# A change to a kernel

A Trainium2 kernel in Tile. Each change is traced through the code before it is run; then its result is given, and at the end why.

## The inputs

From the reference program:

~~~python
D_MODEL = 2048
BATCH = 1
SEQ = 256
DEPTH = 1
N_META = 16
HEAD_DIM = 64
RWKV_HEADS = 16
RWKV_WIDTH = RWKV_HEADS * HEAD_DIM
FOX_HEADS = 16
FOX_WIDTH = FOX_HEADS * HEAD_DIM
DECAY_LORA = 96
AAA_LORA = 96
GATE_LORA = 256
D_FF = -(-8 * D_MODEL // (3 * 256)) * 256
Q_BLOCK = 128
RMS_EPS = 1e-6
GN_EPS = 64e-5
ATTN_SCALE = HEAD_DIM ** -0.5
RWKV_SPLITS = (RWKV_WIDTH, 2 * RWKV_WIDTH, 3 * RWKV_WIDTH,
               3 * RWKV_WIDTH + DECAY_LORA, 3 * RWKV_WIDTH + DECAY_LORA + AAA_LORA)
RWKV_COLS = 3 * RWKV_WIDTH + DECAY_LORA + AAA_LORA + GATE_LORA
FOX_SPLITS = (FOX_WIDTH, 2 * FOX_WIDTH, 3 * FOX_WIDTH)
FOX_COLS = 3 * FOX_WIDTH + FOX_HEADS
N_IN = RWKV_COLS + FOX_COLS + 2 * D_MODEL
kernel_name = 'hybrid_rwkv7_fox_meta_gated_block'
F32 = jnp.float32
_drawn_inputs = setup_inputs
def setup_inputs(seed: int = 0) -> dict:
    key = jax.random.key(seed)
    ks = jax.random.split(key, 24)
    nrm = lambda k, shape, scale: jax.random.normal(k, shape, F32) * scale
    Dp = DEPTH
    return {
        'x': nrm(ks[0], (BATCH, SEQ, D_MODEL), 1.0),
        'meta_tokens': nrm(ks[1], (N_META, D_MODEL), 1.0),
        'norm1_g': 1.0 + nrm(ks[2], (Dp, D_MODEL), 0.05),
        'w_in': nrm(ks[3], (Dp, D_MODEL, N_IN), D_MODEL ** -0.5),
        'rwkv_mu': jax.random.uniform(ks[4], (Dp, RWKV_COLS), F32, 0.0, 1.0),
        'rwkv_w0': jax.random.uniform(ks[5], (Dp, RWKV_WIDTH), F32, -5.0, -1.0),
        'rwkv_w2': nrm(ks[6], (Dp, DECAY_LORA, RWKV_WIDTH), 0.5 * DECAY_LORA ** -0.5),
        'rwkv_a0': nrm(ks[7], (Dp, RWKV_WIDTH), 0.1),
        'rwkv_a2': nrm(ks[8], (Dp, AAA_LORA, RWKV_WIDTH), 0.5 * AAA_LORA ** -0.5),
        'rwkv_g2': nrm(ks[9], (Dp, GATE_LORA, RWKV_WIDTH), GATE_LORA ** -0.5),
        'rwkv_k_k': 0.85 + nrm(ks[10], (Dp, RWKV_WIDTH), 0.05),
        'rwkv_k_a': 1.0 + nrm(ks[11], (Dp, RWKV_WIDTH), 0.05),
        'rwkv_r_k': nrm(ks[12], (Dp, RWKV_HEADS, HEAD_DIM), 0.1),
        'rwkv_gn_w': 1.0 + nrm(ks[13], (Dp, RWKV_WIDTH), 0.05),
        'rwkv_gn_b': nrm(ks[14], (Dp, RWKV_WIDTH), 0.01),
        'fox_q_norm_g': 1.0 + nrm(ks[15], (Dp, HEAD_DIM), 0.05),
        'fox_k_norm_g': 1.0 + nrm(ks[16], (Dp, HEAD_DIM), 0.05),
        'fox_f_bias': jax.random.uniform(ks[17], (Dp, FOX_HEADS), F32, 1.0, 4.0),
        'w_branch_a': nrm(ks[18], (Dp, RWKV_WIDTH, D_MODEL), RWKV_WIDTH ** -0.5),
        'w_branch_b': nrm(ks[19], (Dp, FOX_WIDTH, D_MODEL), FOX_WIDTH ** -0.5),
        'w_o': nrm(ks[20], (Dp, D_MODEL, D_MODEL), D_MODEL ** -0.5),
        'norm2_g': 1.0 + nrm(ks[21], (Dp, D_MODEL), 0.05),
        'w_gate_up': nrm(ks[22], (Dp, D_MODEL, 2 * D_FF), D_MODEL ** -0.5),
        'w_down': nrm(ks[23], (Dp, D_FF, D_MODEL), D_FF ** -0.5),
    }
def setup_inputs(seed=0):
    import zlib
    import numpy as np
    out = dict(_drawn_inputs(seed))
    spreads = {}
    factors = {'rwkv_w2': 6.449,
     'rwkv_a0': 4.238,
     'rwkv_k_k': 21.54,
     'rwkv_k_a': 3.464,
     'rwkv_gn_w': 3.502,
     'rwkv_gn_b': 28.693,
     'fox_q_norm_g': 7.979,
     'fox_k_norm_g': 5.95}
    for name, (base, spread) in spreads.items():
        noise = np.random.default_rng([zlib.crc32(name.encode()), seed]).standard_normal(out[name].shape)
        drawn = base * np.exp(spread * noise) if base else spread * noise
        out[name] = __import__('jax').numpy.asarray(drawn.astype(out[name].dtype))
    for name, factor in factors.items():
        out[name] = (out[name] * factor).astype(out[name].dtype)
    return out
~~~

## The kernel

This version passes the check below. Parts that the changes do not touch are left out, as marked.

~~~python
import math
from contextlib import ExitStack
import concourse.bass as bass
import concourse.tile as tile
from concourse import mybir
from concourse._compat import with_exitstack
from concourse.masks import make_identity
F32 = mybir.dt.float32
F32R = mybir.dt.float32r
I32 = mybir.dt.int32
AF = mybir.ActivationFunctionType
ALU = mybir.AluOpType
AX = mybir.AxisListType
PSUM = bass.MemoryType.PSUM
DRAM = bass.MemoryType.DRAM
P = 128
D = 2048
NMETA = 16
T = 256
L = NMETA + T
HD = 64
MR = HD + NMETA
W = 1024
DFF = 5632
RMS_EPS = 1e-6
GN_EPS = 64e-5
KAPPA = math.exp(-0.5)
NEG = -1.0e30
R1, R2 = 0.703952253, 2.38924456
ROOT = 0.375 * R1
KT = D // P
C_FOX = 3520
C_FL = 6592
C_GATE = 6608
COLS = {}
NCOL = 0
for _n, _k in (("n1", 16), ("mu", 24), ("mu_w", 1), ("mu_a", 1), ("mu_g", 2), ("w0", 8), ("a0", 8), ("k_k", 8),
               ("k_a", 8), ("r_k", 8), ("gn_w", 8), ("gn_b", 8), ("q_g", 1), ("k_g", 1), ("n2", 16)):
    COLS[_n] = NCOL
    NCOL += _k
NLO = 464
RAWB = 4
WB = 4
ZB = 6
MB = 4
EB = 8
GATEB = 3
PSM = 4
WCOLS = 4 * L
PLACE = (0, 16, 24)
APART = (1, 32, 32)
PLACE_T = (8, 16)
SHIFT = 96
LANES = 108
BETWEEN = 2
MIX = 0.47
FAST = list(range(4, 14))
SLOW = [i for i in range(22) if i not in FAST]
ORDER = [SLOW[:4] + [i for pair in zip(FAST, SLOW[4:] + FAST[-1:]) for i in pair],
         SLOW[:1] + [i for pair in zip(FAST, SLOW[1:]) for i in pair] + SLOW[11:]]
# ... lines 61 to 67 stand in the diff
HOP = 3050
SPREAD = 12000
PREP = 5200
LANE = 24000
GAP = 250
HOLD = 3500
LERP = 2800
BIAS = 30000
STEP = 1000
NORM = 6500
SUMS = 3500
X_V = 1900
X_SC = 1600
X_EXP = 1100
X_DIV = 2600
X_PT = 2000
X_PT0 = 4400
Y_SQ = 1400
N_SUM = 2000
N_FIRST = 1800
N_ROOT = 3600
Y_KK = 2900
Y_DECAY = 1400
Y_AB = 6000
Y_MAT = 2900
Y_NEXT = 5200
Y_BONUS = 1200
Y_TRBK = 1400
Y_TRV = 1100
Y_TR0 = 1600
Y_RHS = 1400
Y_U = 1400
Y_XT = 1400
Y_QT = 1200
Y_GN = 1400
FORGET = 14000
SCALES = 2500
@with_exitstack
def hybrid_block(ctx, tc, A, out, dbg=None):
    nc = tc.nc
    dbg = dbg or {}
    x = A["x"][0]
    w_in = A["w_in"][0]
    def dump(name, ap):
        if name in dbg:
            nc.sync.dma_start(dbg[name], ap)
    cp = ctx.enter_context(tc.tile_pool(name="cp", bufs=1))
    wp = ctx.enter_context(tc.tile_pool(name="wp", bufs=1))
    psm = ctx.enter_context(tc.tile_pool(name="psm", bufs=PSM, space=PSUM))
    psa = ctx.enter_context(tc.tile_pool(name="psa", bufs=8 - PSM, space=PSUM))
    dp = ctx.enter_context(tc.tile_pool(name="dp", bufs=1, space=DRAM))
    def main_ps(name):
        return psm.tile([P, 512], F32, tag="main", name=name)
    def aux_ps(name):
        return psa.tile([P, 512], F32, tag="aux", name=name)
    ident = cp.tile([P, P], F32, tag="ident", name="ident")
    make_identity(nc, ident)
    bones = cp.tile([P, P], F32R, tag="bones", name="bones")
    bsum = cp.tile([P, 2], F32, tag="bsum", name="bsum")
    nc.gpsimd.memset(bsum, 0.0)
    mup = cp.tile([P, P], F32, tag="mup", name="mup")
    cmask = cp.tile([P, P], F32, tag="cmask", name="cmask")
    nc.gpsimd.memset(cmask, 0.0)
    nc.gpsimd.affine_select(out=cmask, in_=cmask, compare_op=ALU.is_ge, fill=NEG, base=0,
                            pattern=[[-1, P]], channel_multiplier=1)
    for h in range(2):
        rows = slice(h * HD, (h + 1) * HD)
        nc.gpsimd.memset(bsum[rows, h:h + 1], 1.0)
        nc.gpsimd.memset(mup[rows, :], 1.0)
        for i, op in enumerate((ALU.is_gt, ALU.is_ge)):
            v = mup[rows, i * HD:(i + 1) * HD]
# ... lines 139 to 197 left out
    raw0 = wp.tile([P, 1024], F32, tag="raw", name="raw", bufs=RAWB)
# ... lines 199 to 209 left out
    def xsplit(i, m):
        k = 2 * i + m
        src, sc = (xs[i][:, m, :], vc("n1", k)) if k > 0 else (x0[:, :L], x0[:, L:])
        nc.scalar.activation(xh[:, k, :], src, AF.Copy, scale=sc)
        nc.vector.scalar_tensor_tensor(xl[:, k, :], src, sc, xh[:, k, :].bitcast(F32),
                                       op0=ALU.mult, op1=ALU.subtract)
    def squares(i):
        if i == 0:
            for m, src in enumerate((x0[:, :L], xs[0][:, 1, :])):
                nc.scalar.activation(xsum[:, m, :], src, AF.Square)
            return
        nc.scalar.activation(xs[i], xs[i], AF.Square)
        nc.vector.tensor_tensor(xsum, xsum, xs[i], op=ALU.add)
    def rsqrt_steps(pool, y, x, shape, tag):
        t = shape if pool is None else pool.tile(shape, F32, tag=tag, name=tag)
        nc.vector.tensor_scalar(y.bitcast(I32), x.bitcast(I32), -0.5, 1595932665.0, op0=ALU.mult, op1=ALU.add)
        nc.vector.tensor_tensor(t, y, y, op=ALU.mult)
        nc.vector.scalar_tensor_tensor(t, x, -1.0, t, op0=ALU.mult, op1=ALU.mult)
        nc.vector.scalar_tensor_tensor(y, t, R2, y, op0=ALU.add, op1=ALU.mult)
# ... lines 229 to 231 left out
        nc.vector.scalar_tensor_tensor(t, t, 10.0 / 3.0, t, op0=ALU.add, op1=ALU.mult)
        nc.vector.tensor_scalar(t, t, ROOT, 5.0 * ROOT, op0=ALU.mult, op1=ALU.add)
# ... lines 234 to 238 left out
    def rstd1():
        parts = [et(f"{n}1").bitcast(F32R) for n in ("xqh", "xql")]
        split(*parts, xsum)
        def back():
# ... lines 243 to 246 left out
            nc.vector.tensor_scalar(ms, ps, 1.0 / D, RMS_EPS, op0=ALU.mult, op1=ALU.add)
# ... lines 248 to 258 left out
    def wload(parts, n, between=None, lay=None):
        raw = wp.tile([P, 1024], F32, tag="raw", name="raw", bufs=RAWB)
        wh = wp.tile([P, WCOLS], F32R, tag="wh", name="wh", bufs=WB)
        wl = wp.tile([P, WCOLS], F32R, tag="wl", name="wl", bufs=WB)
        if lay is not None:
            (_, _, shape, ((_, src),)), = parts
            odd, *first = lay
            nc.sync.dma_start(raw.rearrange("p (k c) -> p k c", c=shape[1]), src)
            if odd is None:
                rr = raw.rearrange("p (r c) -> p r c", c=T)
                th, tl = (t.rearrange("p (r c) -> p r c", c=L)[:, :, s:s + T] for t, s in zip((wh, wl), first))
            else:
                rr = raw.rearrange("p (j q c) -> p q j c", q=2, c=shape[1])
                th, tl = ((t if odd else t[:, s:s + 1024]).rearrange("p (q e) -> p q e", q=2)
                          [:, :, odd and s:(odd and s) + 512].rearrange("p q (j c) -> p q j c", c=shape[1])
                          for t, s in zip((wh, wl), first))
            nc.scalar.activation(th, rr, AF.Copy)
            nc.vector.tensor_tensor(tl, rr, th.bitcast(F32), op=ALU.subtract)
            return [(th, tl)]
        res = []
        for prow, c0, shape, srcs in parts:
# ... lines 280 to 283 left out
            kw = {f"d{i}": d for i, d in enumerate(shape)}
            def v(t):
                return t[:prow, c0:c0 + size].rearrange(f"p ({names}) -> p {names}", **kw)
            for sel, src in srcs:
                nc.sync.dma_start(v(raw)[sel], src)
# ... lines 289 to 291 left out
            nc.scalar.activation(wh[:prow, cs_], raw[:prow, cs_], AF.Copy)
            nc.vector.tensor_tensor(wl[:prow, cs_], raw[:prow, cs_], wh[:prow, cs_].bitcast(F32), op=ALU.subtract)
# ... lines 294 to 296 left out
    def kblock(ap):
        return ap.rearrange("(k p) c -> p k c", p=P)
    def mm3(ps, wh, wl, ah, al, first, last):
        nc.tensor.matmul(ps, wh, ah, start=first, stop=False)
        nc.tensor.matmul(ps, wh, al, start=False, stop=False)
# ... lines 302 to 346 left out
    def run(jobs):
        for load, mul in jobs:
# ... lines 349 to 361 left out
    def halves(dst, ps):
        nc.scalar.activation(dst, ps[:, :T], AF.Copy)
        nc.vector.tensor_tensor(dst, dst, ps[:, T:], op=ALU.add)
    def cm_jobs(wap, nk, act, n0, n, post, alloc=main_ps, name="cm", two=True, lay=PLACE):
# ... lines 366 to 368 left out
        def mk(q):
            def load():
                return wload([(P, 0, [kb, cols], [((ALL,), kblock(wap[q * kb * P:(q + 1) * kb * P, :]))])], 1024,
# ... lines 372 to 391 left out
    def lerp(ps, rows, mucol, dst, full, later=None):
# ... lines 393 to 401 left out
        if later is None:
            nc.vector.tensor_tensor(d[:rows, :n], pr, cu, op=ALU.subtract)
        else:
            nc.gpsimd.tensor_tensor(d[:rows, :n], pr, cu, op=ALU.subtract)
        def finish():
            nc.vector.scalar_tensor_tensor(dst, d[:rows, :n], mucol, cu, op0=ALU.mult, op1=ALU.add)
# ... lines 408 to 415 left out
    def split(hi, lo_, src):
        nc.scalar.activation(hi, src, AF.Copy)
        nc.vector.tensor_tensor(lo_, src, hi.bitcast(F32), op=ALU.subtract)
# ... lines 419 to 430 left out
    def lora_jobs():
        box = []
        def mk(q):
            def load():
                raw = raw0 if q == 0 else wp.tile([P, 1024], F32, tag="raw", name="raw", bufs=RAWB)
                wh = wp.tile([P, WCOLS], F32R, tag="wh", name="wh", bufs=WB)
                wl = wp.tile([P, WCOLS], F32R, tag="wl", name="wl", bufs=WB)
                if q > 0:
                    nc.sync.dma_start(raw[:, :2 * NLO], A["lora"][q])
                if 0 < q < 7:
                    xload(q + 1)
                for k in range(2):
                    cs = slice(k * NLO, (k + 1) * NLO)
                    if q == 0 and k == 0:
                        nc.vector.tensor_copy(wh[:, cs], raw[:, cs])
                    xsplit(q, k)
                    if q > 0 or k > 0:
                        nc.scalar.activation(wh[:, cs], raw[:, cs], AF.Copy)
                    nc.vector.tensor_tensor(wl[:, cs], raw[:, cs], wh[:, cs].bitcast(F32), op=ALU.subtract)
# ... lines 450 to 453 left out
            def mul(w):
# ... lines 455 to 459 left out
                for k in range(2):
                    kt = q * 2 + k
                    if q == 0:
                        for i, (w_, x_) in enumerate(((wh, xh), (wh, xl), (wl, xh))):
                            for ps, c0, m, n0, n in outs:
                                nc.tensor.matmul(ps[:m, :n], w_[:, k, c0:c0 + m], x_[:, kt, n0:n0 + n],
# ... lines 466 to 472 left out
                if q == 7:
                    for i, rows in enumerate((96, 112)):
# ... lines 475 to 486 left out
    def lora_post(pw, pa, pg0, pg1):
# ... lines 488 to 490 left out
        split(twh, twl, tw[:96, :L])
        ad = zt_("ad")
        lerp(pa, 96, vc("mu_a")[:96], ad[:96, :L], True)
        split(adh, adl, ad[:96, :L])
        nc.vector.tensor_tensor(fl[flr, :], pa[flr, :L], rsb[flr], op=ALU.mult)
        nc.vector.tensor_scalar(fl[flr, :], fl[flr, :], vc("mu_a")[flr], None, op0=ALU.add)
        for i, pg in enumerate((pg0, pg1)):
# ... lines 498 to 500 left out
            split(sgh[:, i, :], sgl[:, i, :], sg[:, :T])
    def forget_gate():
# ... lines 503 to 507 left out
        nc.vector.scalar_tensor_tensor(fa[flr, :L], fl[flr, :], 0.0, fa[flr, :L], op0=ALU.min, op1=ALU.subtract)
        nc.vector.tensor_tensor_scan(fc[flr, :], ones[flr, 0:1].to_broadcast([16, L]),
                                     fa[flr, :L], 0.0, op0=ALU.mult, op1=ALU.add)
# ... lines 511 to 531 left out
    def head_sums(dst, sqs, name):
# ... lines 533 to 537 left out
        return [(dst[:, 4 * i:4 * i + 4], ps[:, 4 * i:4 * i + 4]) for i in range(2)]
    def head_norms(xs, root, dst, floor, name):
        parts = []
        for m in range(2):
            hi, lo_ = (zt_(f"{n}{name}{m}")[:, :L].bitcast(F32R) for n in ("nh", "nl"))
            split(hi, lo_, xs[m])
# ... lines 544 to 546 left out
        for m in range(2):
            ps = aux_ps(f"{name}{m}")[:, :L]
            for i, part in enumerate(parts[m]):
# ... lines 550 to 563 left out
        for m in range(2):
            nc.vector.tensor_tensor(xs[m], xs[m], zs[m], op=ALU.mult)
            nc.vector.scalar_tensor_tensor(ys[m], xs[m], -3.0, ys[m], op0=ALU.add, op1=ALU.mult)
            nc.vector.scalar_tensor_tensor(dst[:, m, :], ys[m], -0.5, dst[:, m, :], op0=ALU.mult, op1=ALU.mult)
    def rwkv_jobs(g):
# ... lines 569 to 572 left out
        jobs = []
        def post(nm, off, full):
            def f(pss):
                for m in range(2):
                    mc = vc("mu", off // P + g * 2 + m)
                    dst = box[nm]
                    lerp(pss[m], P, mc, dst[:, m, :] if full else dst[:, m, :T], full, box["done"])
            return f
        for nm, off, full in (("k", 1024, True), ("v", 2048, True), ("r", 0, False)):
            n0, n = (0, L) if full else (14, T + 2)
            jobs += cm_jobs(w_in[:, off + c0:off + c0 + 256], KT, xhl, n0, n, post(nm, off, full), name=f"{nm}{g}", lay=APART)
        def load():
            cs_ = slice(c0, c0 + 256)
            return wload([(96, 0, [2, 256], [((ALL, 0), A["rwkv_w2"][0][:, cs_]), ((ALL, 1), A["rwkv_a2"][0][:, cs_])]),
                          (P, 512, [2, 256], [((ALL,), kblock(A["rwkv_g2"][0][:, cs_]))])], 1024)
        def mul(w):
# ... lines 589 to 597 left out
            with tc.manual_schedule(engines={nc.scalar.engine}):
                for m in range(2):
                    nc.scalar.activation(gg[:, m, :], pgs[m], AF.Copy)
                for nm, i, dh, dl, bname in (("sig", 0, twh, twl, "w0"), ("aa", 1, adh, adl, "a0")):
                    dst = box[nm] = et(f"{nm}{g}")
                    for m in range(2):
# ... lines 604 to 606 left out
                        nc.scalar.activation(dst[:, m, :], ps, AF.Sigmoid, bias=vc(bname, 2 * g + m))
                nc.scalar.preload_act_table_set("natural_log_exp_and_others")
            spawn(rwkv_bg(g, box), HOP)
        jobs.append((load, mul))
        return jobs
    def hb(h):
# ... lines 613 to 615 left out
    def bcast(ap, n):
        return ap.unsqueeze(1).to_broadcast([P, n, ap.shape[1]])
    def rwkv_bg(g, box):
# ... lines 619 to 625 left out
        for m in range(2):
            nc.vector.tensor_scalar(kf[:, m, :], ag[:, m, :], 1.0, vi("k_a", m), op0=ALU.subtract, op1=ALU.mult)
        nc.vector.scalar_tensor_tensor(kf, kf, 1.0, kr, op0=ALU.add, op1=ALU.mult)
# ... lines 629 to 636 left out
        yield from head_norms([sq[:, m, :] for m in range(2)], root, kk,
                              lambda x_, ps: nc.vector.tensor_scalar(x_, ps, 1e-24, None, op0=ALU.max), f"ss{g}")
        yield Y_KK
        cs = et(f"cs{g}")
        for m in range(2):
            nc.vector.tensor_tensor_scan(cs[:, m, :], scanm, sg_[:, m, :], 0.0, op0=ALU.mult, op1=ALU.add)
        dd = et(f"dd{g}")
        ex = sg_
        nc.vector.tensor_tensor(ex, cs, sg_, op=ALU.subtract)
# ... lines 646 to 656 left out
        def scaled(i, src):
            body = lambda t: t[:, :, NMETA:].rearrange("p m (c t) -> p m c t", t=HD)
            nc.vector.tensor_tensor(bk[:, :, :, i, :], body(src), body(di), op=ALU.mult)
            nc.vector.tensor_tensor(bk0[:, :, i, 0:NMETA], src[:, :, 0:NMETA], di[:, :, 0:NMETA], op=ALU.mult)
# ... lines 661 to 670 left out
        split(*parts, sq[:, :, :T])
# ... lines 672 to 675 left out
        for m in range(2):
            pss = [aux_ps(f"mat{g}{m}{h}") for h in range(2)]
            for c in range(4):
                for h in range(2):
                    pe_mm(pss[h][:, c * P:(c + 1) * P], bk[hb(h), m, c].rearrange("p x t -> p (x t)"),
                                     ar[hb(h), :, m, tok(c)], start=True, stop=True)
            for h in range(2):
                nc.vector.tensor_tensor(NK[:, h, 4 * m:4 * m + 4, :], pss[h].rearrange("p (c w) -> p c w", w=P),
                                        bcast(mup, 4), op=ALU.mult)
# ... lines 685 to 687 left out
        for m in range(2):
            for h in range(2):
                pe_mm(pss[h][:MR, m * NMETA:(m + 1) * NMETA], bk0[hb(h), m].rearrange("p x t -> p (x t)")[:, :MR],
                      ar[hb(h), 0, m, 0:NMETA], start=True, stop=True)
# ... lines 692 to 710 left out
        for h in range(2):
            for m in range(2):
                nc.gpsimd.tensor_copy(NK[0:HD, h, 4 * m:4 * m + 4, 0:HD],
                                      ar[hb(h), 0, m, NMETA:].rearrange("p (c t) -> p c t", t=HD))
        yield Y_NEXT
        bo = ot(f"bo{g}")
        for m in range(2):
            ps = aux_ps(f"bs{g}{m}")[:, :T]
            for i, part in enumerate(parts):
# ... lines 720 to 722 left out
            nc.gpsimd.tensor_scalar(bo[:, m, :], bo[:, m, :], vi("gn_b", m), None, op0=ALU.add)
# ... lines 724 to 740 left out
        for cc in range(2):
            nc.scalar.activation(SV[HD:, :, cc::2, :].rearrange("p h i d -> p i h d"),
                                 ps[hb(cc), :].rearrange("p (i h d) -> p i h d", h=2, d=HD), AF.Copy)
# ... lines 744 to 759 left out
        for s_ in range(31):
# ... lines 761 to 764 left out
            nc.vector.tensor_tensor(xv, xv, tv, op=ALU.add)
# ... lines 766 to 777 left out
        def step(c, S, BK, SV, NK, X, Y):
# ... lines 779 to 784 left out
            for m, h in mh:
                pe_mm(ps[hb(h), m * HD:(m + 1) * HD], NK[:, h, ii(m), 0:HD], SV[:, h, ii(m), :],
# ... lines 787 to 791 left out
            for m, h in mh:
                pe_mm(ps[hb(h), m * HD:(m + 1) * HD], X[hb(h), ii(m), :], R[hb(h), m, :],
                                 start=True, stop=True)
            if not first:
                psy = aux_ps(f"y{g}{c}")
                for m, h in mh:
                    pe_mm(psy[hb(h), m * HD:(m + 1) * HD], ar[hb(h), 1, m, tok(c)], S0[hb(h), m, :],
# ... lines 799 to 802 left out
            if not last:
                ps = aux_ps(f"s{g}{c}")
                for m, h in mh:
                    pe_mm(ps[hb(h), m * HD:(m + 1) * HD], BK[:, h, ii(m), :], SV[:, h, ii(m), :],
                                     start=True, stop=True)
            if not first:
                for m, h in mh:
                    pe_mm(psy[hb(h), m * HD:(m + 1) * HD], NK[:, h, ii(m), HD:], SV[:, h, ii(m), :],
                          start=False, stop=True, skip=True)
            if not last:
                S2 = st_(f"S{g}{c}")
                dcb = dc[:, :, c + 1:c + 2].to_broadcast([P, 2, HD])
                src = pv2(ps)
                if not first:
                    Sa = st_(f"Sa{g}{c}")
                    nc.vector.tensor_tensor(Sa, src, S0, op=ALU.add)
                    src = Sa
                for h in range(2):
                    nc.vector.tensor_tensor(SVm[0:HD, h, c + 1:c + 6:4, :], src[hb(h)], dcb[hb(h)], op=ALU.mult)
                nc.vector.tensor_tensor(S2, src, dcb, op=ALU.mult)
# ... lines 823 to 855 left out
        nc.vector.tensor_reduce(s1, Y, axis=AX.X, op=ALU.add)
        nc.vector.tensor_scalar(s1, s1, 1.0 / HD, None, op0=ALU.mult)
        nc.vector.tensor_tensor(Y, Y, s1.unsqueeze(2).to_broadcast([P, 8, HD]), op=ALU.subtract)
# ... lines 859 to 861 left out
        nc.vector.tensor_reduce(s2, ysq, axis=AX.X, op=ALU.add)
        nc.vector.tensor_scalar(s1, s2, 1.0 / HD, GN_EPS, op0=ALU.mult, op1=ALU.add)
# ... lines 864 to 870 left out
        for cc in range(2):
            for h in range(2):
                dst = yg[hb(h)].rearrange("p m (e f t) -> p m e f t", f=2, t=HD)[:, :, :, cc, :]
                src = ps[hb(cc), :].rearrange("p (m e h t) -> p m e h t", m=2, e=2, h=2)[:, :, :, h, :]
                if h == cc:
                    nc.scalar.activation(dst, src, AF.Copy)
                else:
                    nc.vector.tensor_copy(dst, src)
        for m in range(2):
            nc.vector.scalar_tensor_tensor(yg[:, m, :], yg[:, m, :], vi("gn_w", m), bo[:, m, :],
                                           op0=ALU.mult, op1=ALU.add)
# ... lines 882 to 890 left out
    def fox_jobs(g):
# ... lines 892 to 895 left out
        jobs = []
# ... lines 897 to 901 left out
        def q_norms(sqs):
            for i, (d, ps) in enumerate(head_sums(hs, sqs, f"fss{g}")):
                nc.vector.tensor_scalar(d, ps, 1.0 / HD, eps1[:, i:i + 1], op0=ALU.mult, op1=ALU.add)
# ... lines 905 to 907 left out
        def k_norms(sqs):
# ... lines 909 to 911 left out
            yield from head_norms(sqs, root, kn,
                                  lambda x_, ps: nc.vector.scalar_tensor_tensor(
                                      x_, ps, 1.0 / HD, epsw, op0=ALU.mult, op1=ALU.add), f"fk{g}")
            ready.append(1)
        def post(dst, n):
            def f(pss):
                sqs = []
                for m in range(2):
                    ps = pss[m]
                    if dst is vv:
                        nc.scalar.activation(dst[:, m, :], ps[:, :n], AF.Copy)
                        continue
                    sq = sqf(m)
                    if dst is qn:
                        halves(dst[:, m, :], ps)
                        nc.scalar.activation(sq[:, :n], dst[:, m, :], AF.Square)
                    else:
                        nc.scalar.activation(sq, ps[:, :n], AF.Square)
                        nc.scalar.activation(dst[:, m, :], ps[:, :n], AF.Copy, scale=qk8)
                    sqs.append(sq)
                if dst is vv:
                    spawn(fox_bg(g, qn, kn, vv, hs, hr, ready), HOP)
                else:
                    spawn((q_norms if dst is qn else k_norms)(sqs), SUMS)
            return f
        for off, dst, n0, n in ((0, qn, NMETA, T), (1024, kn, 0, L), (2048, vv, 0, L)):
            jobs += cm_jobs(w_in[:, off + c0:off + c0 + 256], KT, xhl, n0, n, post(dst, n), name=f"f{off}{g}",
                            lay=PLACE if dst is qn else APART)
        return jobs
    def fox_bg(g, qn, kn, vv, hs, hr, ready):
# ... lines 942 to 959 left out
        def biases(m):
# ... lines 961 to 964 left out
            for h in range(2):
                for t, b_ in enumerate((b1[:, h, :], bias[:, h, :])):
                    nc.gpsimd.tensor_scalar(b_, bias[:, h, :NMETA + (t + 1) * P], cq[:, t, h0 + h:h0 + h + 1],
                                            hs[:, qc(t, m, h)], op0=ALU.add, op1=ALU.mult)
            nc.gpsimd.tensor_tensor(b1[:, :, d0], b1[:, :, d0], cmb, op=ALU.add)
            nc.gpsimd.tensor_tensor(bias[:, :, d1], bias[:, :, d1], cmb, op=ALU.add)
            return b1, bias
        nq = [NMETA + P, L]
        def scores(m, b1, bias):
# ... lines 974 to 976 left out
            for t in range(2):
                for h in range(2):
                    pe_mm(pss[h][:, cq_[t]], qn[hb(h), m, t * P:(t + 1) * P], kn[hb(h), m, :nq[t]],
                          start=True, stop=True)
            for t in range(2):
                n = nq[t]
                for h in range(2):
# ... lines 984 to 986 left out
                    nc.vector.tensor_tensor_reduce(s[:, :n], pss[h][:, cq_[t]], bb, 1.0, -3.0e38, op0=ALU.add,
# ... lines 988 to 996 left out
        for m in range(2):
# ... lines 998 to 1018 left out
            for i in range(3):
                for h in range(2):
                    vs = slice(m * P + h * HD, m * P + (h + 1) * HD)
                    o = po[hb(h), :T]
# ... lines 1023 to 1036 left out
    todo = [(j, b) for j in range(8) for b in range(2)]
# ... lines 1038 to 1044 left out
    def gate_jobs():
        j, b = todo.pop(0)
        def post(pss):
            for m in range(2):
                if gt is None:
# ... lines 1050 to 1052 left out
                    spilled.add((j, b))
# ... lines 1054 to 1062 left out
    while len(todo) > 1:
# ... lines 1064 to 1079 left out
    def split_group(g):
        for dst, src in ((yas, ya), (ybs, yb)):
            gs = slice(2 * g, 2 * g + 2)
            split(dst[:, gs, 0, NMETA:], dst[:, gs, 1, NMETA:], src[:, gs])
    def branch_jobs(j):
# ... lines 1085 to 1088 left out
        jobs = []
        def post(b):
            def f(pss):
                if b == 0:
                    tf = tl.rearrange("p b m t -> p (b m) t")
                    nc.vector.tensor_tensor(tf, tf, bcast(rsb[:, NMETA:], 4), op=ALU.mult)
# ... lines 1095 to 1097 left out
                if b == 1:
                    nc.vector.tensor_tensor(tl[:, 0], tl[:, 0], tl[:, 1], op=ALU.add)
                    split(mgh[:, 2 * j:2 * j + 2, :], mgl[:, 2 * j:2 * j + 2, :], tl[:, 0])
            return f
        for b, (wn, act) in enumerate((("w_branch_a", yas), ("w_branch_b", ybs))):
            jobs += cm_jobs(A[wn][0][:, j * 256:(j + 1) * 256], 8, act, NMETA, T, post(b),
                            alloc=aux_ps, name=f"br{b}{j}", two=False, lay=APART)
        return jobs
    ahead = gate_jobs()
    for g, job in enumerate(ahead):
        run([job])
# ... lines 1109 to 1130 left out
    def sums_of_tokens(sr, name, u0, u1, turned):
        (a11, a21), (a12, a22) = ((u[:, :P], u[:, P:]) for u in (u0, u1))
        sx = sr[:, 1].bitcast(F32)
        if turned:
            for n, x_, y_ in ((0, a21, a22), (1, sx[:, 0], a11)):
                nc.vector.scalar_tensor_tensor(sx[:, n], x_, -1.0, y_, op0=ALU.mult, op1=ALU.subtract)
        else:
            for n, x_, y_, op in ((0, a21, a22, ALU.add), (1, sx[:, 0], a11, ALU.subtract)):
                nc.vector.tensor_tensor(sx[:, n], x_, y_, op=op)
        for n, x_, y_ in ((2, a11, a21), (3, a12, sx[:, 1])):
            nc.vector.tensor_tensor(sx[:, n], x_, y_, op=ALU.subtract)
        yield LATER
        split(sr[:, 0], sr[:, 1], sx)
        d = dp.tile([P, 2, 4, P], F32, tag=name, name=name)
        nc.gpsimd.dma_start(d, sr.bitcast(F32))
        return d
    hsd = []
    def tm_jobs(wap, nk, ah, al, post, name, lay=PLACE_T):
        box = []
        def mk(q):
            def load():
                return wload([(P, 0, [2, 512], [((ALL,), kblock(wap[q * 256:(q + 1) * 256, :]))])], 1024,
                             lay=(None, *lay))
            def mul(w):
# ... lines 1155 to 1157 left out
                end = q == nk // 2 - 1
                for k, t in ((0, 0), (1, 0), (0, 1), (1, 1)):
# ... lines 1160 to 1167 left out
                    if end and k == 1:
# ... lines 1169 to 1171 left out
    for j in range(4):
        js = slice(j * 512, (j + 1) * 512)
        nc.sync.dma_start(hh[:, :, js], x[:, js].rearrange("(t p) c -> p t c", p=P))
        def post(t, ps, j=j, js=js):
            nc.vector.tensor_tensor(hh[:, t, js], ps, hh[:, t, js], op=ALU.add)
# ... lines 1177 to 1182 left out
            for k in range(4 * j, 4 * j + 4):
# ... lines 1184 to 1188 left out
                split(hts[:, k, 0, NMETA:], hts[:, k, 1, NMETA:], tmp)
                tmps.append(tmp)
                if k % 2:
                    sr = wo.tile([P, 2, 4, P], F32R, tag="hs", name=f"hs{k // 2}r", bufs=2)
                    sums = sums_of_tokens(sr, f"hs{k // 2}", *tmps[-2:], True)
                    try:
                        while True:
                            next(sums)
                    except StopIteration as e:
                        hsd.append(e.value)
        run(tm_jobs(A["w_o"][0][:, js], KT, mgh, mgl, post, f"wo{j}"))
    finish_job()
    nc.vector.tensor_reduce(rs2, ss2, axis=AX.X, op=ALU.add)
    ms2 = hp.tile([P, 2], F32, tag="ms2", name="ms2")
    nc.vector.tensor_scalar(ms2, rs2, 1.0 / D, RMS_EPS, op0=ALU.mult, op1=ALU.add)
    rsqrt_small(hp, rs2, ms2, [P, 2], "rst2")
    wo_pool.__exit__(None, None, None)
    mg_pool.__exit__(None, None, None)
    ys_pool.__exit__(None, None, None)
    y_pool.__exit__(None, None, None)
    ap_pool = tc.tile_pool(name="ap", bufs=1, side="right", reuse_waits="tile")
    acp = ap_pool.__enter__()
    NF = DFF // P
    act = {}
    def room(half, j, name, dtype=F32):
        return acp.tile([P, 4, T], dtype, tag=f"{half}{j}", name=name)
    def act_of(j):
        if j not in act:
            act[j] = [room(half, j, f"ac{half}{j}", F32R) for half in "hl"]
        return act[j]
    wgu = A["w_gate_up"][0]
    ssd = {}
    gu_pool = tc.tile_pool(name="gu", bufs=1, reuse_waits="tile")
    gu = gu_pool.__enter__()
    obs = gu.tile([P, 2, P], F32, tag="bu", name="ob")
    for tag, n, dtype, bufs in (("bv", 256, F32, 1), ("fh", 784, F32R, 1), ("fl", 784, F32R, 1), ("ub", 1024, F32, 1),
                                ("hb", 1024, F32, 1), ("fr", 1024, F32, 2)):
        gu.tile([P, n], dtype, tag=tag, name=f"{tag}0", bufs=bufs)
    for t in range(2):
        nc.vector.tensor_copy(obs[:, t], rs2[:, t:t + 1].to_broadcast([P, P]))
    def spread():
        prb = aux_ps("prb")[:, :T]
        for t in range(2):
            pe_tr(prb[:, t * P:(t + 1) * P], obs[:, t], ident)
        nc.vector.tensor_copy(rsb2, prb)
        return
        yield
    spawn(spread(), SPREAD)
    def home(t):
        return t.rearrange("p (a n c) -> p a n c", a=2, n=4)
    homes = [home(gu.tile([P, 1024], F32R, tag=f"home{i}", name=f"home{i}")) for i in (2, 3, 0, 1)]
    homes = homes[2:] + homes[:2]
    for j in PLAIN[-2:]:
        homes += [home(room(half, j, f"home{half}{j}", F32R).rearrange("p m c -> p (m c)")) for half in "hl"]
    def gates_of(j):
        return room(*(("l", BLOCK[-1]) if j == PLAIN[-2] else ("h", j)), f"gates{j}")
    def plain_jobs(j):
        gs = []
        rb = bcast(rsb2, 4)
        def post_gate(pss):
            g = gates_of(j)
            gs.append(g)
            for m in range(4):
                halves(g[:, m], pss[m])
            def rest():
                nc.vector.tensor_tensor(g, g, rb, op=ALU.mult)
                yield LATER
                nc.scalar.activation(g, g, AF.Silu)
            spawn(rest(), LATER)
        def post_up(pss):
            ub = gu.tile([P, 4, T], F32, tag="ub", name=f"ub{j}")
            for m in range(4):
                halves(ub[:, m], pss[m])
            def rest():
                nc.vector.tensor_tensor(ub, ub, gs[0], op=ALU.mult)
                yield LATER
# ... lines 1265 to 1276 stand in the diff
        return (cm_jobs(wgu[:, j * 512:(j + 1) * 512], KT, hts, NMETA, T, post_gate, name=f"gt{j}")
                + cm_jobs(wgu[:, DFF + j * 512:DFF + (j + 1) * 512], KT, hts, NMETA, T, post_up, alloc=aux_ps if j == PLAIN[-1] else main_ps, name=f"up{j}"))
    def token(i, k, t):
        at = NMETA + t * P
        return tuple(hts[:, 2 * i + k, a, at:at + P] for a in range(2))
    def block_jobs(j):
        gbs = []
        def group(col, post, name):
            box = []
            def mk(i):
                src = wgu[i * 256:(i + 1) * 256, col + j * 512:col + (j + 1) * 512]
                first, end = i == 0, i == KT // 2 - 1
                raws = []
# ... lines 1290 to 1301 stand in the diff
                    w = [wp.tile([P, WCOLS], F32R, tag=t, name=t, bufs=WB)[:, c:c + 1024]
                         for t, c in zip(("wh", "wl"), PLACE_T)]
                    split(*w, raws[0])
                    return w
                def product(at, a, w, n, opens=False, closes=False):
                    o = box[0][at]
                    hi, lo_ = (x_[:, n * 256:(n + 1) * 256] for x_ in w)
                    nc.tensor.matmul(o, a[0], hi, start=first and opens, stop=False, skip_group_check=True)
                    nc.tensor.matmul(o, a[1], hi, start=False, stop=False, skip_group_check=True)
                    nc.tensor.matmul(o, a[0], lo_, start=False, stop=end and closes, skip_group_check=True)
                    slot(3 * 256 / 2.4)
                def s_of(n):
                    return tuple(homes[i][:, a, n, :] for a in range(2))
                def mul0(w):
                    if first:
                        b = [aux_ps(f"{name}{n}") for n in range(4)]
# ... lines 1318 to 1330 stand in the diff
            return [mk(i) for i in range(KT // 2)]
# ... lines 1332 to 1338 stand in the diff
                nc.vector.tensor_tensor(o, a, b, op=ALU.add)
        def post_gate(ps):
            gb = gates_of(j).rearrange("p (t m) c -> p t (m c)", t=2)
            gbs.append(gb)
            sums(gb, ps, f"bg{j}")
            def rest():
                for t in range(2):
                    nc.scalar.activation(gb[:, t], gb[:, t], AF.Silu, scale=rs2[:, t:t + 1])
                return
                yield
            spawn(rest(), 2 * LATER)
        def post_up(ps):
            hb = gu.tile([P, 2, 512], F32, tag="hb", name=f"hb{j}")
            sums(hb, ps, f"bh{j}")
            def turn():
                nc.vector.tensor_tensor(hb, hb, gbs[0], op=ALU.mult)
                yield FOLD
                pts = [aux_ps(f"bt{j}{b}") for b in range(2)]
                for b, pt in enumerate(pts):
                    for m in range(2):
                        for t in range(2):
                            c = (2 * b + m) * P
                            pe_tr(pt[:, m * T + t * P:m * T + (t + 1) * P], hb[:, t, c:c + P], ident)
                yield LATER
                for b, pt in enumerate(pts):
                    split(*(t[:, 2 * b:2 * b + 2] for t in act_of(j)), pt.rearrange("p (m t) -> p m t", m=2))
            spawn(turn(), LATER)
        return [group(0, post_gate, f"bg{j}"), group(DFF, post_up, f"bh{j}")]
    def nudge(w):
        lo_ = w[0][1]
        while len(lo_.shape) > 2:
            lo_ = lo_[:, 0]
        nc.gpsimd.tensor_copy(hp.tile([P, 1], F32, tag="nudge", name="nudge"), lo_[:, 0:1].bitcast(F32))
    firm = tc.manual_schedule(engines={e.engine for e in (nc.tensor, nc.vector, nc.scalar, nc.gpsimd, nc.sync)})
    firm.__enter__()
# ... lines 1374 to 1383 stand in the diff
        w = load()
        queue.append((mul, w))
        if len(queue) > AHEAD:
            mul, v = queue.pop(0)
            mul(v)
# ... lines 1389 to 1395 stand in the diff
    drain()
    firm.__exit__(None, None, None)
    wdn = A["w_down"][0]
    fast = FAST
    def tokens(i, k, t):
        return [a[:, 2 * (i % 2) + k, t * P:(t + 1) * P] for a in act_of(i // 2)]
    finish_job()
    gu_pool.__exit__(None, None, None)
    ht_pool.__exit__(None, None, None)
    dn_pool = tc.tile_pool(name="dnp", bufs=1, reuse_waits="tile")
    dn = dn_pool.__enter__()
    sst = dn.tile([P, len(fast), 2, 3, P], F32R, tag="sst", name="sst")
    hh = dn.tile([P, 2, D], F32, tag="hh", name="hh2")
    def sums_of(i):
        nc.gpsimd.dma_start(sst[:, fast.index(i)], ssd[i][:, :, :3])
        for a, t in enumerate(tokens(i, 0, 1)):
            nc.gpsimd.dma_start(t, ssd[i][:, a, 3])
    def a_of(i, k, t):
        return tokens(i, k, t)
    def s_of(i, n):
        return a_of(i, 0, 1) if n == 3 else tuple(sst[:, fast.index(i), a, n, :] for a in range(2))
    def rows(ap):
        return ap.rearrange("p (r c) -> p r c", c=T)
    def product(ps, a, w, half, first, last):
        o = ps.rearrange("p (a c) -> p a c", a=2)
        hi, lo_ = (x_[:, 2 * half:2 * half + 2] for x_ in w)
        nc.tensor.matmul(o, a[0], hi, start=first, stop=False)
        nc.tensor.matmul(o, a[1], hi, start=False, stop=False)
        nc.tensor.matmul(o, a[0], lo_, start=False, stop=last)
        slot(3 * 512 / 2.4)
    def split_tiles():
        return [wp.tile([P, WCOLS], F32R, tag=t, name=t, bufs=WB).rearrange("p (r c) -> p r c", c=L)[:, :, s:s + T]
                for t, s in zip(("wh", "wl"), PLACE_T)]
    def slow_jobs(i, cg, cs, end):
        def mk(x_):
            def load():
                j = 2 * cg + x_
                return wload([(P, 0, [2, 512], [((ALL,), kblock(wdn[i * 256:(i + 1) * 256, j * 512:(j + 1) * 512]))])],
                             1024, lay=(None, *PLACE_T))
            def mul(w):
                if not cs:
                    cs.extend(main_ps(f"dn{cg}{n}") for n in range(4))
                first = i == ORDER[cg][0]
                for t in range(2):
                    for k in range(2):
                        product(cs[2 * t + x_], a_of(i, k, t), w[0], k, first and k == 0, end and k == 1)
                    if end:
                        post(cg, t, x_, cs[2 * t + x_])
            return load, mul
        return [mk(0), mk(1)]
    def fetch(i, cg):
        q = dn.tile([P, 2, 1024], F32, tag="q", name=f"q{cg}{i}", bufs=2)
        for k in range(2):
            nc.sync.dma_start(q[:, k, :], wdn[i * 256 + k * P:i * 256 + (k + 1) * P, cg * 1024:(cg + 1) * 1024])
        return q
    def fast_jobs(i, cg, q, cs, ps, end):
        ts = []
        def tile_of():
            ts.append(dn.tile([P, 2, 512], F32, tag="tt", name="tt", bufs=2))
            return ts[-1]
        def half_split(src, n=4):
            w = split_tiles()
            split(*(t[:, :n] for t in w), rows(src)[:, :n])
            return w
        def load0():
            w = half_split(q[:, 0], 2)
            nc.vector.tensor_tensor(tile_of(), q[:, :, 512:], q[:, 0].rearrange("p (x c) -> p x c", x=2),
                                    op=ALU.subtract)
            return w
        def load1():
            w = half_split(q[:, 1])
            t = tile_of()
            nc.vector.tensor_tensor(t[:, 0], q[:, 1, 512:], ts[0][:, 0], op=ALU.subtract)
            nc.vector.tensor_tensor(t[:, 1], q[:, 1, :512], t[:, 0], op=ALU.subtract)
# ... lines 1470 to 1475 left out
        def mul0(w):
            if not ps:
                ps.extend(aux_ps(f"dnp{cg}{n}") for n in range(4))
            product(ps[0], a_of(i, 0, 0), w, 0, first, end)
        def mul1(w):
            product(cs[1], s_of(i, 3), w, 1, False, False)
            product(cs[0], a_of(i, 1, 0), w, 0, False, False)
        def mul2(w):
            product(ps[1], s_of(i, 0), w, 0, first, end)
            product(ps[3], s_of(i, 2), w, 1, first, end)
        def mul3(w):
            product(ps[2], s_of(i, 1), w, 0, first, end)
            product(cs[2], a_of(i, 1, 1), w, 1, False, False)
            if end:
                sums_of_products(cg, ps)
        return [(load0, mul0), (load1, mul1), (load2, mul2), (load3, mul3)]
    def scaled(t, o, x_):
        nc.vector.scalar_tensor_tensor(o, x_, rs2[:, t:t + 1], o, op0=ALU.mult, op1=ALU.add)
    def sums_of_products(cg, ps):
        p1, p5, p6, p7 = ps
        h11, h12, h21, h22 = (hh[:, t, (2 * cg + x_) * 512:(2 * cg + x_ + 1) * 512] for t in range(2) for x_ in range(2))
        u = dn.tile([P, 512], F32, tag="u", name=f"u{cg}", bufs=1)
        nc.scalar.activation(u, p1, AF.Copy)
        nc.vector.tensor_tensor(u, p6, u, op=ALU.add)
        for o, x_ in ((h11, p1), (h12, p5), (h12, u)):
            scaled(0, o, x_)
        nc.vector.tensor_tensor(u, p7, u, op=ALU.add)
        for o, x_ in ((h22, p5), (h21, u), (h22, u)):
            scaled(1, o, x_)
    def post(cg, t, x_, ps):
        j = 2 * cg + x_
# ... lines 1507 to 1529 left out
    for cg in range(2):
        cs, ps = [], []
        for i in ORDER[cg]:
            if i in QUICK[cg]:
                at = quads.index((i, cg)) + 1
                if at < len(quads):
                    got[quads[at]] = fetch(*quads[at])
# ... lines 1537 to 1598 left out
~~~

## The check

Each version is built for the chip and then run in the instruction-level simulator with its race detector on. The run must end, and the outputs must be finite and agree with the reference within bounds. A version can fail by a data race, a semaphore race, a deadlock, NaN or inf, wrong values, a read of memory that it has not written, or a refusal by the build. The simulator fills memory that was never written with NaN and refuses most reads of bytes that still belong to an earlier tile. Tile gives a tile its slot at its first write; tiles of one tag take their slots in the order in which the code first writes them, while other ready work may be reordered; a deadlock over slots is found when the kernel is built. The race detector takes semaphore waits and drains, with what follows from them, as order. Queue order serves between TensorE's matmuls and transposes, except in the row-tile case below; on another engine it does not order a compute instruction's write after an earlier compute instruction's read, whatever the distance. It also counts as data races, when nothing orders them, two engines on one PSUM bank and 32-partition quadrant, reads included; two matmuls from different row tiles of one tiling mode into one bank and quadrant; and two Pool instructions in which different Q7 cores both read or both write the same 16 partitions, the cores being counted from each operand's start partition. A wait on an engine's compute instruction covers its earlier compute instructions. Most reads of SBUF or PSUM bytes last written under another tensor's name are refused, padding included.

## Change 1, to the kernel above

~~~diff
--- before.py
+++ after.py
@@ -61,7 +61,7 @@
 QUICK = [FAST[:-1], FAST]
 PLAIN = list(range(8))
 BLOCK = list(range(8, 11))
-STARTS = (6, 23, 42, 59, 78, 95)
+SPANS = ((8, 26, (11, 17, 21)), (28, 43, ()), (45, 62, (51, 59)), (64, 80, (75,)), (82, 97, ()), (99, 114, ()))
 FOLD = 6000
 AHEAD = 3
 LATER = 2500
@@ -1265,12 +1265,9 @@
                 split(*act_of(j), ub)
                 for i in range(2):
                     if 2 * j + i in FAST:
-                        yield LATER
+                        yield (i + 1) * LATER
                         shape = "p (a n c) -> p a n c"
-                        if i == 0 and j < PLAIN[-2]:
-                            sr = room("l", BLOCK[-1], f"ss{2 * j + i}r", F32R).rearrange("p m c -> p (m c)")
-                        else:
-                            sr = gu.tile([P, 1024], F32R, tag="hb", name=f"ss{2 * j + i}r")
+                        sr = room("l", BLOCK[-1], f"ss{2 * j + i}r", F32R).rearrange("p m c -> p (m c)")
                         ssd[2 * j + i] = yield from sums_of_tokens(sr.rearrange(shape, a=2, n=4), f"ss{2 * j + i}",
                                                                    ub[:, 2 * i], ub[:, 2 * i + 1], False)
             spawn(rest(), LATER)
@@ -1290,12 +1287,14 @@
                 def load0():
                     raw = gu.tile([P, 1024], F32, tag="fr", name="fr", bufs=2)
                     raws.append(raw)
-                    nc.sync.dma_start(raw.rearrange("p (k c) -> p k c", c=512), kblock(src))
+                    rn = raw.rearrange("p (n c) -> p n c", c=256)
+                    for k, to in enumerate((rn[:, 0::3], rn[:, 1:3])):
+                        nc.sync.dma_start(to, src[k * P:(k + 1) * P, :].rearrange("p (x c) -> p x c", x=2))
                     w = [gu.tile([P, 784], F32R, tag=t, name=t)[:, c:c + 768] for t, c in zip(("fh", "fl"), PLACE_T)]
-                    split(*w, raw[:, 256:])
-                    b12, b11, b22, b21 = (raw[:, n * 256:(n + 1) * 256] for n in range(4))
-                    for o, x_, y_, op in ((b11, b11, b12, ALU.subtract), (b12, b22, b12, ALU.subtract),
-                                          (b22, b22, b11, ALU.add), (b21, b21, b22, ALU.subtract)):
+                    split(*w, raw[:, :768])
+                    b11, b21, b22, b12 = (raw[:, n * 256:(n + 1) * 256] for n in range(4))
+                    nc.vector.tensor_tensor(rn[:, 0::3], rn[:, 0::2], bcast(b12, 2), op=ALU.subtract)
+                    for o, x_, y_, op in ((b22, b22, b11, ALU.add), (b21, b21, b22, ALU.subtract)):
                         nc.vector.tensor_tensor(o, x_, y_, op=op)
                     return w
                 def load1():
@@ -1318,13 +1317,13 @@
                         box.append({n: b[c // 2][:, (c % 2) * 256:(c % 2 + 1) * 256]
                                     for c, n in enumerate(("p1", "c12", "c11", None, "p7", "p5", "p6", "c21"))})
                     product("p1", token(i, 0, 0), w, 0, True)
-                    product("c12", s_of(3), w, 1, False, True)
-                    product("c11", token(i, 1, 0), w, 2, True, True)
+                    product("c12", s_of(3), w, 2, False, True)
+                    product("c11", token(i, 1, 0), w, 1, True, True)
                 def mul1(w):
-                    product("p7", s_of(2), w, 0, True)
-                    product("p5", s_of(0), w, 1, False, True)
+                    product("p7", s_of(2), w, 3, True)
+                    product("p5", s_of(0), w, 0, False, True)
                     product("p6", s_of(1), w, 2, True)
-                    product("c21", token(i, 1, 1), w, 3, False, True)
+                    product("c21", token(i, 1, 1), w, 1, False, True)
                     if end:
                         post(box[0])
                 return [(load0, mul0), (load1, mul1)]
@@ -1332,7 +1331,7 @@
         def sums(dst, ps, name):
             u, v = (gu.tile([P, 256], F32, tag=n, name=f"{name}{n}") for n in ("bu", "bv"))
             def at(t, x_):
-                return dst[:, t, 256 * (1 - x_):256 * (2 - x_)]
+                return dst[:, t, 256 * x_:256 * (x_ + 1)]
             nc.scalar.activation(u, ps["p1"], AF.Copy)
             for o, a, b in ((at(0, 0), ps["c11"], u), (u, ps["p6"], u), (v, ps["p5"], u), (at(0, 1), ps["c12"], v),
                             (u, ps["p7"], u), (at(1, 0), ps["c21"], u), (at(1, 1), ps["p5"], u)):
@@ -1374,10 +1373,11 @@
     plain = [job for j in PLAIN for job in plain_jobs(j)]
     groups = [g for j in BLOCK for g in block_jobs(j)]
     todo, at = [], 0
-    for n, g in zip(STARTS, groups):
-        for i, job in enumerate(job for block in g for job in block):
-            todo += plain[at:n + i] + [job]
-            at = n + i
+    for (n, end, spare), g in zip(SPANS, groups):
+        jobs = [job for block in g for job in block]
+        for p, job in zip([p for p in range(n, end + 1) if p not in spare], jobs):
+            todo += plain[at:p] + [job]
+            at = p
     todo += plain[at:]
     queue, loads = [], list(zip(homes, hsd))
     for n, (load, mul) in enumerate(todo):
@@ -1389,7 +1389,7 @@
         if loads and isinstance(w[0], tuple):
             if n > 1:
                 nudge(w)
-            if n % 2 or n == 0 or n > STARTS[0]:
+            if n % 2 or n == 0 or n > SPANS[0][0]:
                 nc.gpsimd.dma_start(*loads.pop(0))
     for mul, v in queue:
         mul(v)
~~~

### Trace

1. Hunks.
 - Hunk 1: `STARTS` becomes `SPANS`, giving positions for the six block groups.
 - Hunk 2: `sr` for every fast pair goes to `room("l", BLOCK[-1], ...)`, tag `l10` of `acp` (one slot). Tag `hb` of `gu` loses a user, and the second pair waits `2 * LATER`.
 - Hunk 3: `load0` uses two DMAs into blocks of 256, a split of `raw[:, :768]`, and one merged subtraction.
 - Hunk 4: new block numbers in `mul0` and `mul1`.
 - Hunk 5: `at(t, x_)` addresses `256 * x_`.
 - Hunks 6 and 7: `todo` is built from `SPANS`, and the home-load condition uses 8.

2. Layout of `raw`. For k=0, `rn[:, 0::3]` names blocks 0 and 3, so columns 0:256 land in block 0 and 256:512 in block 3. For k=1, blocks 1 and 2 get the lower rows. The names `b11, b21, b22, b12` for blocks 0..3 therefore fit, with column half x as index x. Source and destination are both [128, 2, 256], and all 1024 columns are written. The old code called the first half column 2 and undid that with `1 - x_`. The new `at` drops the swap together with it.

3. Opening weights. The split of blocks 0..2 gives b11, b21, b22 at n = 0, 1, 2. `p1` uses 0 (b11), `c12` uses 2 (b22), `c11` uses 1 (b21). The old code had b11, b22, b21 at 0, 1, 2 with `c12` on 1 and `c11` on 2. The products are the same.

4. Merged subtraction. Output blocks are 0 and 3, first input blocks 0 and 2, second input b12 twice. Results: block 0 = b11-b12, block 3 = b22-b12. Could writing block 3 spoil b12 before it is read? Element i of b12 is read at steps i and 256+i, and written only at step 256+i, from its own read. The op is fp32 with two tensor inputs, which by the Trainium skill's VectorE page has no two-port mode, so the split-halves hazard does not arise. Both inputs start at partition 0. Then b22 += block 0 and b21 -= b22, as before.

5. Second weights. `split(*w, raws[0])` gives blocks 0: b11-b12, 1: b21 sum, 2: b22 sum, 3: b22-b12. `p7` takes 3, `p5` 0, `p6` 2, `c21` 1. The old assignment was p7: b22-b12, p5: b11-b12, p6: b22 sum, c21: b21 sum. It agrees. The order of products and the `opens`/`closes` flags are unchanged, so each bank is still opened by its first product (p1, c11, p7, p6). The second `start` in the same bank (none of c12, p5, c21 has one) does not occur.

6. Counting `SPANS`. Each group has 8 × 2 = 16 jobs. 8..26 less 3 is 16, 28..43 is 16, 45..62 less 2 is 16, 64..80 less 1 is 16, 82..97 is 16, 99..114 is 16. `zip` drops none. There are 8 × 16 = 128 plain jobs, and the tail is added after 114.

7. Home loads. Plain loads return lists of tuples. n = 0, 1, 3, 5, 7 pop five; then n = 9, 11, 13 (plain 8, 9, 10) pop the other three. The first block mul comes after the load of n = 11. `homes[5]` is first needed by group job 10 (position 20), `homes[7]` by job 14. All are loaded earlier in code.

8. Homes in `h6`, `l6`, `h7`, `l7`. The last readers are group 6 jobs 8..11 at positions 107..110 for homes 4 and 5, and 12..15 at 111..114 for 6 and 7. `act_of(6)` is written about 5000 after plain 111. `gates_of(7)` takes `h7` after plain 119. Both follow the last readers.

9. Tag `l10`. Users in order are sr4..sr11, gates6, sr12, sr13, then the low half of act 10. Within one j, with clock from `post_up`: the ub multiply is at 2500, the split at 5000, the first `sr` write at 7500 with its DMA at 10000, the second write at 15000 with its DMA at 17500. A plain job is 8 × 320 = 2560, block jobs are 960 or 1280. From plain 95 to plain 103 is over 20000, so sr11 is finished before gates6 is first written. The last reader of gates6 is the ub multiply at 2500, before sr12.

10. sr13 against act 10. After plain 111 come block 1280, plain, block 960, plain, block 1280: 8640. `turn` then writes act at 2500 + 6000 + 2500 later, near 19640. sr13's DMA is at 17500, or about 17920 with rounding to 320 ticks. The order holds, with a margin near 2000.

11. Aux banks, four slots. `turn` of group 2 first writes `pts` at 8500 after its end. The new gap to group 3 is plains 43 and 44 (5120), where it was four plains. Then `mul0` writes b[0] and b[1] (960), plain 45 takes 2560, and `mul1` starts at 8640 to write b[2] and b[3]. Do `pts` come first? Ticks run 8320, 8640, so a task due at 8500 or 8560 fires on the last slot of plain 45, just ahead of `mul1`. The bodies of `slot` and `spawn` are left out; were the task to fire only after `p6`, with all four banks taken, `pts` would wait on banks freed only at the group's end, a deadlock.

12. With `pts` first, b[2] waits for the split at about 11000. Does anything on ScalarE or VectorE before that split wait on `mul1`? The next load, `load1` of position 48, reuses the `wh` slot four users back: plain 45, which is already past. The load that needs the slot of `mul1` is plain 48's, issued after plain 46's mul, by clock 12480. The split is earlier, and no plain post falls in between (the next is at 47). Group 4 to 5 (80 to 82) has the same distances.

13. After group 6, `turn` takes its banks at 8500 and frees them at 11000, around plain 118. The aux tiles of `up7` start at 120.

14. Weighing. The algebra, the counts and tag `l10` close. The riskiest access is the first write of `pts` beside the next group's banks, closed only by `FOLD` and the product clock, narrowly and through unseen lines. The forecast is a pass, with deadlock as the alternative.

Verdict before the run: it passes the check (chance of passing: 66 in 100).

### Result

The version passed the check.

## Why change 1 passed

A near version deadlocked:

~~~text
DeadlockException: Deadlock detected!
Tile wh_14920 (needed by I-14923, InstActivation from kernel.py::275) is waiting for a slot of tag 'wh' (without tag= or offset=, a tile's tag is its name) of pool 'wp' (bufs=4); all of that tag's slots are held by wh_14815, wh_14843, wh_14866, wh_14888.
Tile bt100_14899 (needed by I-14901, InstMatmult from kernel.py::321) is waiting for a slot of tag 'aux' of pool 'psa' (bufs=4); all of that tag's slots are held by up7_0_14820, up7_1_14821, up7_2_14822, up7_3_14823.
[cut]
~~~

From that version to this one:

~~~diff
--- before.py
+++ after.py
@@ -62,5 +62,5 @@
 PLAIN = list(range(8))
 BLOCK = list(range(8, 11))
-SPANS = ((8, 26), (28, 45), (47, 64), (66, 83), (85, 102), (104, 120))
+SPANS = ((8, 26, (11, 17, 21)), (28, 43, ()), (45, 62, (51, 59)), (64, 80, (75,)), (82, 97, ()), (99, 114, ()))
 FOLD = 6000
 AHEAD = 3
@@ -1374,7 +1374,6 @@
     groups = [g for j in BLOCK for g in block_jobs(j)]
     todo, at = [], 0
-    for (n, end), g in zip(SPANS, groups):
+    for (n, end, spare), g in zip(SPANS, groups):
         jobs = [job for block in g for job in block]
-        spare = [p for p in range(end, n, -1) if p % 8][1:2 * (end - n + 1 - len(jobs)):2]
         for p, job in zip([p for p in range(n, end + 1) if p not in spare], jobs):
             todo += plain[at:p] + [job]
~~~

The easiest place to break is the end of the last block group. Its `turn` needs two `aux` slots for `pts`, and the last plain tile takes all four of them through `alloc=aux_ps if j == PLAIN[-1] else main_ps`. Those `up7` products are plain jobs 120 to 127.

This version ends the group with `(99, 114, ())`. After that job, `LATER` plus `FOLD` gives 8500. At about 2560 per plain job, that falls in plain 117. The `split` 2500 later falls in plain 118, so `pts` is done before plain 120 opens `up7`.

The near version's `(104, 120)` put the last block job just before plain 120, so `turn` came about 8500 later, near plain 123. The message shows `bt100` waiting while `up7_0` to `up7_3` hold every `aux` slot. Those slots are freed only after plain 127. Its products likely stand behind the `bt100` transposes on TensorE, and so do the products that the four `wh` tiles wait for.

The rule, stated under "The check" and in keeping with the message, is that a slot is taken at first write. The order was closed into a cycle by the position of the group. The algebra of the renumbered blocks also holds: `rn[:, 0::3]` and `rn[:, 1:3]` match the new product indices and `256 * x_`.

On a chip. No chip run of this version is shown, and a pass in the simulator leaves that open.

The trace in hindsight. The forecast was right. Step 13 decided it in two sentences: banks taken at 8500 and freed at 11000, "around plain 118", with `up7` from 120. That is the order the near version broke.

Step 14 ranked the gap between groups 2 and 3 as the main risk. The near version had the same gap of two plain jobs (45 to 47, 83 to 85), and the printed part of its message names, for tag `aux`, only `bt100` against `up7`. The pass settles the doubt for this build.

Steps 9 to 13 rest on a plain job of 8 × 320 = 2560 and on how `slot` and `spawn` fire, both in left-out lines. Step 12's claim that the split precedes the blocking load was not run by itself.

To carry over. When block groups are moved among jobs that share a pool tag, add the deferred delays to each group's end, and check that its late tiles get and free their slots before a long-lived set of the same tag takes all of them.
